# A change to a kernel

A Trainium2 kernel in Tile for eight cores. Each change is traced through the code before it is run; then its result is given, and at the end why.

## The inputs

From the reference program:

~~~python
D_MODEL = 2048
BATCH = 1
SEQ = 512
DEPTH = 1
CTX_LEN = 256
GRID_W = 64
N_MIXERS = 2
N_HEADS = 16
HEAD_DIM = D_MODEL // N_HEADS
WIN_ROWS = 8
WIN_COLS = 16
Q_COLS = 16
K_COLS = Q_COLS + WIN_COLS
POOL_WINDOWS = (2, 4, 8, 16)
N_POOL_GROUPS = len(POOL_WINDOWS)
POOL_GROUP = D_MODEL // N_POOL_GROUPS
D_FF = -(-8 * D_MODEL // (3 * 256)) * 256
N_ADA = 6
LN_EPS = 1e-5
DN_ALPHA = (2 * DEPTH) ** 0.25
DN_BETA = (8 * DEPTH) ** -0.25
N_NA_LAYERS = len([i for i in range(DEPTH) if i % N_MIXERS == 0])
N_POOL_LAYERS = DEPTH - N_NA_LAYERS
kernel_name = "hybrid_natten_pool_deepnorm_dit"
_drawn_inputs = setup_float32
def setup_float32(seed: int = 0) -> dict:
    key = jax.random.key(0)
    ks = jax.random.split(key, 20)
    f32 = jnp.float32
    def nrm(k, shape, s):
        return jax.random.normal(k, shape, f32) * s
    v_scale = jnp.concatenate([jnp.ones((2 * D_MODEL,), f32), jnp.full((D_MODEL,), DN_BETA, f32)])
    return {
        "x": nrm(ks[0], (BATCH, SEQ, D_MODEL), 1.0),
        "c": nrm(ks[1], (BATCH, D_MODEL), 1.0),
        "ctx": nrm(ks[2], (BATCH, CTX_LEN, D_MODEL), 1.0),
        "c_ctx": nrm(ks[3], (D_MODEL,), 1.0),
        "ada_w": nrm(ks[4], (DEPTH, D_MODEL, N_ADA * D_MODEL), 0.5 * D_MODEL ** -0.5),
        "ada_b": nrm(ks[5], (DEPTH, N_ADA * D_MODEL), 0.02),
        "ln_mix_g": 1.0 + nrm(ks[6], (DEPTH, D_MODEL), 0.02),
        "ln_mix_b": nrm(ks[7], (DEPTH, D_MODEL), 0.02),
        "ln_ffn_g": 1.0 + nrm(ks[8], (DEPTH, D_MODEL), 0.02),
        "ln_ffn_b": nrm(ks[9], (DEPTH, D_MODEL), 0.02),
        "na_w_qkv": nrm(ks[10], (N_NA_LAYERS, D_MODEL, 3 * D_MODEL), D_MODEL ** -0.5) * v_scale,
        "na_w_o": nrm(ks[11], (N_NA_LAYERS, D_MODEL, D_MODEL), DN_BETA * D_MODEL ** -0.5),
        "na_rpb": nrm(ks[12], (N_NA_LAYERS, N_HEADS, 2 * WIN_ROWS - 1, 2 * WIN_COLS - 1), 0.1),
        "pool_w": nrm(ks[13], (N_POOL_LAYERS, N_POOL_GROUPS, POOL_GROUP, POOL_GROUP), DN_BETA * POOL_GROUP ** -0.5),
        "pool_scale": 1.0 + nrm(ks[14], (N_POOL_LAYERS, D_MODEL), 0.05),
        "ffn_w_in": nrm(ks[15], (DEPTH, D_MODEL, 2 * D_FF), D_MODEL ** -0.5),
        "ffn_w_out": nrm(ks[16], (DEPTH, D_FF, D_MODEL), DN_BETA * D_FF ** -0.5),
    }
def setup_float32(seed=0):
    import zlib
    import numpy as np
    out = dict(_drawn_inputs(seed))
    spreads = {}
    factors = {'ctx': 7.255,
     'c_ctx': 3.069,
     'ada_b': 6.55,
     'ln_mix_g': 2.779,
     'ln_mix_b': 2.808,
     'ln_ffn_g': 23.764,
     'ln_ffn_b': 22.959,
     'na_rpb': 200.0}
    for name, (base, spread) in spreads.items():
        noise = np.random.default_rng([zlib.crc32(name.encode()), seed]).standard_normal(out[name].shape)
        drawn = base * np.exp(spread * noise) if base else spread * noise
        out[name] = __import__('jax').numpy.asarray(drawn.astype(out[name].dtype))
    for name, factor in factors.items():
        out[name] = (out[name] * factor).astype(out[name].dtype)
    return out
def setup_inputs():
    return {k: jnp.asarray(v).astype(jnp.bfloat16) for k, v in setup_float32(0).items()}
~~~

## The kernel

This version passes the check below. Parts that the changes do not touch are left out, as marked.

~~~python
from contextlib import ExitStack
import concourse.bass as bass
from concourse import mybir
AXES = ("core_a", "core_b", "hbm")
GROUPS = [list(range(8))]
BF = mybir.dt.bfloat16
F32 = mybir.dt.float32
ACTF = mybir.ActivationFunctionType
ALU = mybir.AluOpType
ENG = mybir.EngineType
AX = mybir.AxisListType
ALPHA = 2.0 ** 0.25
EPS = 1e-5
NEG = -1e30
# ... lines 15 to 24 left out
def kernel(tc, ins, outs):
    nc = tc.nc
    out = outs[0]
    with ExitStack() as st:
        pp = st.enter_context(tc.sbuf_pool(name="persist", bufs=1))
        ps = st.enter_context(tc.psum_pool(name="psum", bufs=1))
        dp = st.enter_context(tc.tile_pool(name="dram", bufs=1, space=bass.MemoryType.DRAM))
        est = ExitStack()
        ep = est.enter_context(tc.sbuf_pool(name="early", bufs=1))
        def bank(shape, dt=F32, name="bk"):
            return ps.tile(shape, dt, tag="b", bufs=6, name=name)
        def abank(shape, dt=F32, name="ab"):
            return ps.tile(shape, dt, tag="a", bufs=2, name=name)
        st.enter_context(tc.manual_schedule(engines={ENG.PE, ENG.SP, ENG.Activation, ENG.DVE}))
        pid = nc.sync.partition_id()
        def xchg(dst, src, stream, **kw):
            with tc.collective(replica_groups=GROUPS, shared_outs=[dst], sems=1, stream=stream) as cc_:
                (recv,) = cc_.sems
                inc = cc_.remote_dma_broadcast_einops(dst, src, remote_sem=recv, **kw)
                cc_.wait_inc(recv, inc, acquire=[dst])
# ... lines 45 to 50 left out
        blkq = pp.tile([128, 128], F32, name="blkq")
        nblkq = pp.tile([128, 128], F32, name="nblkq")
# ... lines 53 to 59 left out
        nc.scalar.dma_start(out=c_sb[:, 0, :], in_=ins["c"][0].rearrange("(p t) -> p t", t=16))
        nc.scalar.dma_start(out=c_sb[:, 1, :], in_=ins["c_ctx"].rearrange("(p t) -> p t", t=16))
# ... lines 62 to 64 left out
        nc.gpsimd.affine_select(out=ident[:], in_=onesf[:], pattern=[[1, 128]], compare_op=ALU.is_equal,
                                fill=0.0, base=0, channel_multiplier=-1)
        nc.gpsimd.affine_select(out=anti[:], in_=onesf[:], pattern=[[1, 128]], compare_op=ALU.is_equal,
                                fill=0.0, base=-127, channel_multiplier=1)
        nc.gpsimd.affine_select(out=rep16[:], in_=onesf[0:16, :], pattern=[[0, 8], [1, 16]], compare_op=ALU.is_equal,
                                fill=0.0, base=0, channel_multiplier=-1)
        nc.gpsimd.affine_select(out=sel8[:], in_=onesf[0:8, :], pattern=[[0, 16], [1, 8]], compare_op=ALU.is_equal,
                                fill=0.0, base=0, channel_multiplier=-1)
        nc.gpsimd.affine_select(out=identf[:], in_=onesf[:], pattern=[[1, 128]], compare_op=ALU.is_equal,
                                fill=0.0, base=0, channel_multiplier=-1)
        nc.gpsimd.memset(blkq[:], 1.0 / D)
        nc.gpsimd.affine_select(out=blkq[:], in_=blkq[:], pattern=[[-8, 16], [0, 8]], compare_op=ALU.is_ge,
                                fill=0.0, base=0, channel_multiplier=1)
        nc.gpsimd.affine_select(out=blkq[:], in_=blkq[:], pattern=[[8, 16], [0, 8]], compare_op=ALU.is_ge,
                                fill=0.0, base=7, channel_multiplier=-1)
# ... lines 80 to 82 left out
        nc.gpsimd.tensor_scalar(nblkq[:], blkq[:], -1.0, None, ALU.mult)
        nc.gpsimd.memset(mk16[:], 0.0)
        for s, j in ((0, 0), (1, 1), (2, 3)):
            m = mk16[:, s, :]
            if j == 1:
                nc.gpsimd.affine_select(out=m, in_=m, pattern=[[1, 32]], compare_op=ALU.is_ge, fill=NEG,
                                        base=-15, channel_multiplier=1)
                nc.gpsimd.affine_select(out=m, in_=m, pattern=[[-1, 32]], compare_op=ALU.is_ge, fill=NEG,
                                        base=30, channel_multiplier=-1)
            elif j == 0:
                nc.gpsimd.affine_select(out=m, in_=m, pattern=[[1, 32]], compare_op=ALU.is_ge, fill=NEG,
                                        base=-7, channel_multiplier=1)
                nc.gpsimd.affine_select(out=m[:, 16:32], in_=m[:, 16:32], pattern=[[-1, 16]], compare_op=ALU.is_ge,
                                        fill=NEG, base=22 - 16, channel_multiplier=-1)
            else:
                nc.gpsimd.affine_select(out=m[:, 0:16], in_=m[:, 0:16], pattern=[[1, 16]], compare_op=ALU.is_ge,
                                        fill=NEG, base=-23, channel_multiplier=1)
                nc.gpsimd.affine_select(out=m, in_=m, pattern=[[-1, 32]], compare_op=ALU.is_ge, fill=NEG,
                                        base=38, channel_multiplier=-1)
        nc.scalar.dma_start(out=pad[0:15, :, 16:47], in_=ins["na_rpb"][0].rearrange("h d x -> d h x"))
        adaw = ins["ada_w"][0].rearrange("(p t) (s c) -> p t s c", t=16, s=6)
        adab = ins["ada_b"].rearrange("o (s c) -> o s c", s=6)
        cols = bass.ds(pid * 256, 256)
# ... lines 106 to 112 stand in the diff
            if i == 3:
                for u in range(2):
                    for s in range(2):
                        nc.sync.dma_start(out=ada1[6 + s][:, 2 * u:2 * u + 2],
                                          in_=adaw[:, 12 + 2 * u:14 + 2 * u, s, cols])
        xs = ep.tile([128, 4, 256], BF, name="xs")
        cs = ep.tile([128, 2, 256], BF, name="cs")
        abrow = pp.tile([1, 6, 256], BF, name="abrow")
        load_ada1(0)
        nc.sync.dma_start(out=xs[:], in_=ins["x"][0].rearrange("(t p) d -> p t d", p=128)[:, :, cols])
        load_ada1(1)
        load_ada1(2)
        nc.sync.dma_start(out=abrow[:], in_=adab[:, :, cols])
        load_ada1(3)
        wq_d = ins["na_w_qkv"][0].rearrange("(k p) (s c) -> k p s c", p=128, s=3)
        wqkv = ep.tile([128, KT, 3, 256], BF, name="wqkv")
        KORD = [2 * R + i for i in range(2) for R in range(8)]
        nc.sync.dma_start(out=cs[:], in_=ins["ctx"][0].rearrange("(t p) d -> p t d", p=128)[:, :, cols])
        scr = dp.tile([2, 16, 64], BF, name="scr")
        wload = [nc.sync.dma_start(out=wqkv[:, kt], in_=wq_d[kt, :, :, cols]) for kt in KORD]
        th = pp.tile([128, 2, 16], F32, name="th")
        nc.scalar.activation(th[:], c_sb[:], ACTF.Tanh, scale=0.5)
        nc.scalar.dma_start(out=scr[:].rearrange("h d x -> d h x"), in_=pad[:])
        sc = pp.tile([128, 16, 2], BF, name="sc")
# ... lines 137 to 144 stand in the diff
        for t in range(16):
            for s in range(2):
                for i in range(2):
                    nc.tensor.matmul(pm[:, s, i], ada1[2 * (t // 4) + s][:, t % 4, i * 128:(i + 1) * 128], sc[:, t, :],
                                     start=first, stop=False, skip_group_check=True)
                    first = False
            if t == 7:
                for i in range(2):
                    for q in range(4):
                        nc.tensor.transpose(pts[i][:, q * 128:(q + 1) * 128], xs[:, q, i * 128:(i + 1) * 128],
                                            ident[:])
        for s in range(2):
            for i in range(2):
                nc.tensor.matmul(pm[:, s, i], abrow[:, s, i * 128:(i + 1) * 128], ones_row[:, 0:2],
                                 start=False, stop=True, skip_group_check=True)
        hx = [ep.tile([128, 8, 512], BF, name=f"hx{i}") for i in range(2)]
        hxc = [ep.tile([128, 8, 256], BF, name=f"hxc{i}") for i in range(2)]
        hm = [ep.tile([128, 512], BF, name=f"hm{i}") for i in range(2)]
        hc = [ep.tile([128, 256], BF, name=f"hc{i}") for i in range(2)]
        def x_send(i):
# ... lines 165 to 167 left out
            nc.scalar.copy(ho[:, 4:8], pi[:, 4:8])
            xchg(hx[i][:], hm[i][:], "j2" if i else "j0", repeat="R p f -> S p R f")
        x_send(0)
        mods = pp.tile([128, 8], F32, name="mods")
        mod = pp.tile([128, 8, 8], F32, name="mod")
        nc.scalar.copy(mods[:, 0:4], pm[:, 0].rearrange("p i v -> p (i v)"))
        mop = nc.vector.tensor_scalar(mods[:, 4:8], pm[:, 1].rearrange("p i v -> p (i v)"), 1.0, None, ALU.add)
        tc.add_manual_dep(wload[1].ins, mop.ins.name,
                          mybir.DependencyInfo(mybir.DependencyClass.Sync, mybir.DependencyReason.DATA),
                          reason="weights behind the parameter gather")
        xchg(mod[:], mods[:], "j2", repeat="R p f -> S p R f")
        for i in range(2):
            for q in range(2):
                nc.tensor.transpose(pts[i][:, 512 + q * 128:640 + q * 128], cs[:, q, i * 128:(i + 1) * 128], ident[:])
        def warm(n, rhs=None):
            pw = abank([128, 512], name="pw")
            rhs = g2r[:, 0:2].rearrange("p t f -> p (t f)") if rhs is None else rhs
            for _ in range(n):
                nc.tensor.matmul(pw[:], ident[:], rhs, start=True, stop=True)
        warm(NWARM, xs[:, 0:2].rearrange("p t f -> p (t f)"))
# ... lines 188 to 204 stand in the diff
        for i in range(8):
            nc.sync.dma_start(out=wo[:, 2 * i:2 * i + 2],
                              in_=ins["na_w_o"][0].rearrange("(k p) c -> p k c", p=128)[:, 2 * i:2 * i + 2])
        xres = pp.tile([128, 4, 256], BF, name="xres")
        nc.sync.dma_start(out=xres[:], in_=ins["x"][0][bass.ds(pid * 64, 64), :].rearrange(
            "(j a) (q f) -> (a q) j f", j=4, q=8))
        win = pp.tile([128, KT, 2 * FF], BF, name="win")
        win_d = ins["ffn_w_in"][0].rearrange("(k p) (s c) -> k p s c", p=128, s=2)
        for u in range(2):
            for kt in range(KT):
                nc.sync.dma_start(out=win[:, kt, 352 * u:352 * u + 352],
                                  in_=win_d[kt, :, 0, bass.ds(pid * FF + 352 * u, 352)])
                nc.sync.dma_start(out=win[:, kt, FF + 64 + 320 * u:FF + 384 + 320 * u],
                                  in_=win_d[kt, :, 1, bass.ds(pid * FF + 320 * u, 320)])
        nc.sync.dma_start(out=win[:, :, FF:FF + 64],
                          in_=win_d.rearrange("k p s c -> p k s c")[:, :, 1, bass.ds(pid * FF + 640, 64)])
        pmk = abank([128, 96], name="pmk")
# ... lines 222 to 253 stand in the diff
                    nc.tensor.matmul(pv[g // 2][:, g % 2], hx_k[:, g * 128:(g + 1) * 128], wqkv[:, kt, 2],
                                     start=s_ and g % 2 == 0, stop=e_, skip_group_check=True)
                if n_ == 2:
# ... lines 257 to 262 stand in the diff
            if n0 == 0:
                pkc = bank([128, 2, 256], name="pkc")
                pvc = bank([128, 2, 256], name="pvc")
            for n_ in range(n0, n0 + 8):
                kt = KORD[n_]
                s_, e_ = n_ == 0, n_ == KT - 1
                hc_k = hxc[kt % 2][:, kt // 2]
                sh_, sc_ = mods_of(kt, 1)
                nc.scalar.activation(hc_k, hc_k, ACTF.Identity, scale=sc_, bias=sh_)
                for h in range(2):
                    nc.tensor.matmul(pkc[:, h], wqkv[:, kt, 1, h * 128:(h + 1) * 128], hc_k, start=s_ and h == 0,
                                     stop=e_, skip_group_check=True)
                for g in range(2):
                    nc.tensor.matmul(pvc[:, g], hc_k[:, g * 128:(g + 1) * 128], wqkv[:, kt, 2],
                                     start=s_ and g == 0, stop=e_, skip_group_check=True)
        kT = pp.tile([128, 2, 512], BF, name="kT")
        kcT = pp.tile([128, 2, 256], BF, name="kcT")
        V = pp.tile([128, 4, 256], BF, name="V")
        Vm = pp.tile([128, 2, 256], BF, name="Vm")
        Vc = pp.tile([128, 2, 256], BF, name="Vc")
        nc.vector.tensor_copy(kT[:, 0], pk[0][:])
        nc.scalar.copy(kT[:, 1], pk[1][:])
        nc.vector.tensor_copy(kcT[:], pkc[:])
        nc.scalar.copy(V[:, 0:2], pv[0][:])
        nc.vector.tensor_copy(V[:, 2:4], pv[1][:])
        nc.scalar.copy(Vc[:], pvc[:])
        nc.gpsimd.tensor_copy(Vm[0:64, 0], V[0:64, 2])
        nc.gpsimd.tensor_copy(Vm[64:128, 0], V[64:128, 0])
        nc.gpsimd.tensor_copy(Vm[0:64, 1], V[0:64, 3])
# ... lines 292 to 310 stand in the diff
            s = bank([128, 512], name="sc_ps")
            qv = qT[:, h, j * 128:(j + 1) * 128]
            ko = kT[:, h].rearrange("p (o x) -> p o x", o=8)
            nc.tensor.matmul(s[:, 256:512], qv, kcT[:, h], start=True, stop=True)
            if j in (0, 3):
                o0 = 0 if j == 0 else 4
                nc.tensor.matmul(s[:, 0:256], qv, ko[:, o0:o0 + 4], start=True, stop=False)
            else:
                o0 = 1 if j == 1 else 3
                nc.tensor.matmul(s[:, 0:64], qv, ko[:, o0 + 3], start=True, stop=False)
                nc.tensor.matmul(s[:, 64:256], qv, ko[:, o0:o0 + 3], start=False, stop=False)
            sl = (0, 1, 1, 2)[j]
            nc.tensor.matmul(s[:, 0:256], anti[:], biast[:, h, sl].rearrange("p o x -> p (o x)"), start=False,
                             stop=True)
            ST[j, h] = s
            if post:
                att_p(j, h)
        def att_p(j, h):
# ... lines 329 to 335 stand in the diff
        def att_n(j, h):
            P, rs = ST[j, h]
            ri = pp.tile([128, 1], F32, tag="ri", bufs=4, name="ri")
            nc.vector.reciprocal(ri[:], rs[:])
            nc.vector.tensor_scalar(P[:], P[:], ri[:], None, ALU.mult)
        def att_t(j, h):
            P, rs = ST[j, h]
            pt = bank([128, 512], BF, name="ptp")
            for t in range(4):
                nc.tensor.transpose(pt[:, t * 128:(t + 1) * 128], P[:, t * 128:(t + 1) * 128], ident[:])
            PT = pp.tile([128, 512], BF, tag="PT", bufs=2, name="PT")
            nc.scalar.copy(PT[:], pt[:])
            ST[j, h] = PT
        def att_o(j, h):
            PT = ST.pop((j, h))
            hs = slice(h * 128, (h + 1) * 128)
            tl = [(V[:, 0, hs], V[:, 1, hs]), (Vm[:, 0, hs], V[:, 1, hs]), (Vm[:, 1, hs], V[:, 2, hs]),
                  (V[:, 2, hs], V[:, 3, hs])][j]
            po = bank([128, 128], name="po")
            vs = [tl[0], tl[1], Vc[:, 0, hs], Vc[:, 1, hs]]
            for t in range(4):
                nc.tensor.matmul(po[:], vs[t], PT[:, t * 128:(t + 1) * 128], start=t == 0, stop=t == 3)
# ... lines 358 to 369 stand in the diff
                                     stop=True)
        a2r = pp.tile([128, 2, 256], F32, name="a2r")
        g1r = pp.tile([128, 256], F32, name="g1r")
        g2r = pp.tile([128, 8, 256], BF, name="g2r")
        lnb = pp.tile([128, 4, 256], F32, name="lnb")
        lna = pp.tile([128, 2, 256], F32, name="lna")
        A2 = pp.tile([128, 256], F32, name="A2")
        B2 = pp.tile([128, 256], F32, name="B2")
# ... lines 378 to 386 stand in the diff
        def ln_vec():
            for i in range(2):
                pl = abank([128, 512], name="pl")
                nc.tensor.matmul(pl[:], sel8[:], lnv[:, 2 * i:2 * i + 2].rearrange("q s f -> q (s f)"), start=True,
                                 stop=True)
                nc.scalar.copy(lnb[:, 2 * i:2 * i + 2].rearrange("q s f -> q (s f)"), pl[:])
                if i == 0:
                    nc.vector.tensor_scalar(lna[:].rearrange("q s f -> q (s f)"), pl[:], ALPHA, None, ALU.mult)
        def ln_mods():
            nc.vector.tensor_tensor(A2[:], lnb[:, 0], a2r[:, 1], ALU.mult)
            nc.vector.tensor_tensor(B2[:], lnb[:, 1], a2r[:, 1], ALU.mult)
            nc.vector.tensor_tensor(B2[:], B2[:], a2r[:, 0], ALU.add)
        oTr, ysd = {}, {}
        yrec = [pp.tile([128, 2, 256], BF, name=f"yr{i}") for i in range(2)]
        def gather_o(j):
            oTr[j] = pp.tile([128, 8, 256], BF, tag="oTr", bufs=2, name="oTr")
            xchg(oTr[j][:], oTs[j][:].rearrange("p h t -> p (h t)"), f"j{j}", repeat="R p f -> S p R f")
        def wo_j(j):
            py = bank([128, 256], name="py")
            for k in range(KT):
                nc.tensor.matmul(py[:], oTr[j][:, k // 2, (k % 2) * 128:(k % 2 + 1) * 128], wo[:, k], start=k == 0,
                                 stop=k == KT - 1)
# ... lines 409 to 454 stand in the diff
            else:
# ... lines 456 to 476 stand in the diff
            nc.gpsimd.tensor_tensor(out=rstd[:], in0=ve[:], in1=neghalf[:, 0:1], op=ALU.pow)
            LN[key] = (t, mv, rstd)
        def ln_out(key, nj, outs_):
            t, mv, rstd = LN[key]
            us = {}
            for n_, (dst, g, b) in enumerate(outs_):
                for jj in range(nj):
                    u = pp.tile([128, 256], F32, tag=f"lnu{n_}", bufs=2, name="lnu")
# ... lines 485 to 491 stand in the diff
            ln_in(("m", j), yrec[hf][:, jj:jj + 1], 1, xres[:, j:j + 1], ALPHA)
        def ln1_b(j):
            ln_stat(("m", j), 1)
        def ln1_c(j):
            h2b[j] = pp.tile([128, 1, 256], BF, tag="h2b", bufs=2, name="h2b")
            ln_out(("m", j), 1, [(h2b[j], A2[:], B2[:])])
        def ln1_d(j):
            hf, jj = j // 2, j % 2
            pt = abank([128, 2, 128], BF, name="pth")
            for i in range(2):
                nc.tensor.transpose(pt[:, i], h2b[j][:, 0, i * 128:(i + 1) * 128], ident[:])
            hs = pp.tile([128, 2, 8, 16], BF, tag="hs", bufs=2, name="hs")
            nc.scalar.copy(hs[:].rearrange("p i q a -> p i a q"), pt[:].rearrange("p i (a q) -> p i a q", q=8))
            xchg(h2r[hf][:, jj].rearrange("p R i q a -> p R (i q a)"), hs[:].rearrange("p i q a -> p (i q a)"),
                 f"j{j}", repeat="R p f -> S p R f")
# ... lines 507 to 522 stand in the diff
        for m in range(6):
            r0 = m * 128 if m < 5 else FF - 128
            for s in range(4):
                nc.sync.dma_start(out=wout[:, m, s * 512:(s + 1) * 512],
                                  in_=wout_d[r0:r0 + 128, s * 512:(s + 1) * 512])
        x1a = [lp.tile([128, 2, 256], F32, name=f"x1{i}") for i in range(2)]
        h2r = [lp.tile([128, 2, 8, 2, 8, 16], BF, name=f"h2r{i}") for i in range(2)]
        aT = [lp.tile([128, 6, 2, 8, 16], BF, name=f"aT{i}") for i in range(2)]
        for i in range(2):
            nc.vector.memset(aT[i][0:64, 5], 0.0)
        def ffn_in(hf, m):
            pg = bank([128, 2, 256], name="pg")
            sg = lp.tile([128, 256], F32, tag="sg", bufs=2, name="sg")
            def rhs(kt):
                return h2r[hf][:, :, :, kt % 2, kt // 2]
            if m < 5:
                for s in range(2):
                    c0 = (0, FF + 64)[s] + m * 128
                    for kt in range(KT):
                        nc.tensor.matmul(pg[:, s], win[:, kt, c0:c0 + 128], rhs(kt), start=kt == 0, stop=kt == KT - 1)
                nc.scalar.activation(sg[:], pg[:, 0], ACTF.Silu)
                nc.vector.tensor_tensor(aT[hf][:, m].rearrange("p j R a -> p (j R a)"), sg[:], pg[:, 1], ALU.mult)
            else:
                for kt in range(KT):
                    nc.tensor.matmul(pg[:, 0], win[:, kt, 640:768], rhs(kt), start=kt == 0, stop=kt == KT - 1)
# ... lines 548 to 554 stand in the diff
            cut = [(0, 512), (512, 512), (1024, 512)] + ([(1536, 256), (1792, 256)] if j == 3 else [(1536, 512)])
            for c0, w in cut:
                po = bank([128, w], name="po2")
                for m in range(6):
                    nc.tensor.matmul(po[:], aT[hf][:, m, jj].rearrange("p R a -> p (R a)"), wout[:, m, c0:c0 + w],
                                     start=m == 0, stop=m == 5)
                nc.vector.tensor_tensor(y2[:].rearrange("p q f -> p (q f)")[:, c0:c0 + w], po[:],
                                        g2r[:].rearrange("p q f -> p (q f)")[:, c0:c0 + w], ALU.mult)
            rc = lp.tile([128, 8, 256], BF, tag="rc", bufs=2, name="rc")
            xchg(rc[:], y2[:], f"j{j}", rearrange="R (S a) q f -> S (a q) R f")
            y2r[j] = rc
        oview = out[0].rearrange("(R j a) (q f) -> j (a q) R f", R=8, j=4, q=8)
        def fin_a(j, on_pe):
            hf, jj = j // 2, j % 2
            if on_pe:
                pr = bank([128, 1, 256], name="pr")
                nc.tensor.matmul(pr[:, 0], identf[:], x1a[hf][:, jj], start=True, stop=False)
                for R in range(8):
                    nc.tensor.matmul(pr[:, 0], ident[:], y2r[j][:, R], start=False, stop=R == 7)
                ln_in(("f", j), pr, 1, None, 1.0)
            else:
                pr = lp.tile([128, 1, 256], F32, tag="prs", bufs=1, name="prs")
                nc.vector.tensor_reduce(pr[:, 0], y2r[j][:].rearrange("p R f -> p f R"), AX.X, ALU.add)
                ln_in(("f", j), pr, 1, x1a[hf][:, jj:jj + 1], 1.0)
# ... lines 579 to 610 stand in the diff
        gather_o(3)
        ln1_e(0)
        ln1_e(1)
        ffn_in(0, 2)
        wo_j(2)
        wo_j(3)
        ln1_a(2)
        ffn_in(0, 3)
        ln1_b(2)
        ln1_c(2)
        ln1_a(3)
        ffn_in(0, 4)
        ln1_d(2)
        ln1_b(3)
        ln1_c(3)
        ffn_in(0, 5)
        ln1_d(3)
        ln1_e(2)
        ln1_e(3)
        ffn_out(0)
        ffn_out(1)
        ffn_in(1, 0)
        ffn_in(1, 1)
        fin_a(0, False)
        ffn_in(1, 2)
        fin_b(0)
        fin_a(1, False)
        ffn_in(1, 3)
        ffn_in(1, 4)
        fin_b(1)
        ffn_in(1, 5)
        ffn_out(2)
        ffn_out(3)
        fin_a(2, True)
# ... lines 645 to 647 stand in the diff
~~~

## The check

Each version is built for the chip and then run in the instruction-level simulator with its race detector on. The run must end, and the outputs must be finite and agree with the reference within bounds. A version can fail by a data race, a semaphore race, a deadlock, NaN or inf, wrong values, a read of memory that it has not written, or a refusal by the build. The simulator fills memory that was never written with NaN and refuses most reads of bytes that still belong to an earlier tile. Tile gives a tile its slot at its first write; tiles of one tag take their slots in the order in which the code first writes them, while other ready work may be reordered; a deadlock over slots is found when the kernel is built.

## Change 1, to the kernel above

~~~diff
--- before.py
+++ after.py
@@ -106,7 +106,7 @@
         ada1 = []
         def load_ada1(i):
             for s in range(2):
-                t = ep.tile([128, 4, 256], BF, tag="ada", bufs=14, name="ada1")
+                t = ep.tile([128, 4, 256], BF, tag="ada", bufs=12, name="ada1")
                 if i < 3:
                     nc.sync.dma_start(out=t[:], in_=adaw[:, 4 * i:4 * i + 4, s, cols])
                 ada1.append(t)
@@ -137,8 +137,12 @@
         s1 = pp.tile([128, 2, 16], F32, name="s1")
         nc.vector.scalar_tensor_tensor(s1[:], th[:], 1.0, c_sb[:], ALU.add, ALU.mult)
         nc.vector.tensor_scalar(sc[:].rearrange("p t v -> p v t"), s1[:], 0.5, None, ALU.mult)
-        scr_b = ep.tile([128, 16, 128], BF, name="scr_b")
-        nc.vector.tensor_copy(scr_b[:], sc[:, :, 0:1].to_broadcast([128, 16, 128]))
+        scf = pp.tile([128, 16], F32, name="scf")
+        nc.vector.tensor_scalar(scf[:], s1[:, 0], 0.5, None, ALU.mult)
+        onesb = pp.tile([128, 128], BF, name="onesb")
+        nc.gpsimd.memset(onesb[:], 1.0)
+        scr_b = ep.tile([128, 6, 128], BF, name="scr_b")
+        nc.vector.tensor_copy(scr_b[:], sc[:, 10:16, 0:1].to_broadcast([128, 6, 128]))
         pm = abank([128, 2, 2, 2], name="pm")
         pts = [bank([128, 768], BF, name=f"pt{i}") for i in range(2)]
         first = True
@@ -188,17 +192,9 @@
         def c_send(i):
             (nc.scalar.copy if i else nc.vector.tensor_copy)(hc[i][:], pts[i][:, 512:768])
             xchg(hxc[i][:], hc[i][:], "j3" if i else "j1", repeat="R p f -> S p R f")
-        bt = pp.tile([128, 2, 512], BF, name="bt")
-        sap = scr[:]
-        for r in range(8):
-            src = bass.AP(sap.tensor, sap.offset + r * 64, [[1, 16], [1024, 2], [1, 512]])
-            nc.sync.dma_start(out=bt[16 * r:16 * r + 16], in_=src)
-        lnv = pp.tile([8, 4, 256], BF, name="lnv")
-        for i, n in enumerate(("ln_mix_g", "ln_mix_b", "ln_ffn_g", "ln_ffn_b")):
-            nc.sync.dma_start(out=lnv[:, i], in_=ins[n][0].rearrange("(q f) -> q f", q=8))
         ada2 = []
         for t in range(16):
-            a = ep.tile([128, 4, 256], BF, tag="ada", bufs=14, name="ada2")
+            a = ep.tile([128, 4, 256], BF, tag="ada", bufs=12, name="ada2")
             nc.sync.dma_start(out=a[:], in_=adaw[:, t, 2:6, cols])
             ada2.append(a)
         wo = pp.tile([128, KT, 256], BF, name="wo")
@@ -222,32 +218,59 @@
         nc.tensor.matmul(pmk[:], rep16[:], mk16[:].rearrange("c s k -> c (s k)"), start=True, stop=True)
         mk = pp.tile([128, 3, 32], BF, name="mk")
         nc.vector.tensor_copy(mk[:].rearrange("p s k -> p (s k)"), pmk[:])
-        biast = pp.tile([128, 2, 3, 4, 64], BF, name="biast")
-        OFF = (0, -8, -16)
-        for h in range(2):
-            btv = bt[:, h].rearrange("p (r x) -> p r x", x=64)
-            for s in range(3):
-                for (slot, ok, n) in (((0, 0, 4),) if s != 1 else ((0, 3, 1), (1, 0, 3))):
-                    x0 = 16 + OFF[s] + 8 * ok
-                    for u in range(n):
-                        nc.gpsimd.tensor_tensor(
-                            out=biast[:, h, s, slot + u].rearrange("p (r c) -> p r c", c=8),
-                            in0=btv[:, :, x0 + 8 * u:x0 + 8 * u + 8],
-                            in1=mk[:, s, 8 * (ok + u):8 * (ok + u) + 8].unsqueeze(1).to_broadcast([128, 8, 8]),
-                            op=ALU.add)
         pk = [bank([128, 512], name=f"pk{h}") for h in range(2)]
         pv = [bank([128, 2, 256], name=f"pv{g}") for g in range(2)]
         pkc = pvc = None
         def mods_of(kt, v):
             R, a = kt // 2, 2 * (kt % 2) + v
             return mod[:, R, a:a + 1], mod[:, R, 4 + a:5 + a]
+        bt = pp.tile([128, 2, 512], BF, name="bt")
+        lnv = pp.tile([8, 4, 256], BF, name="lnv")
+        biast = pp.tile([128, 2, 3, 4, 64], BF, name="biast")
+        def bias_tiles():
+            sap = scr[:]
+            for r in range(8):
+                src = bass.AP(sap.tensor, sap.offset + r * 64, [[1, 16], [1024, 2], [1, 512]])
+                nc.scalar.dma_start(out=bt[16 * r:16 * r + 16], in_=src)
+            for i, n in enumerate(("ln_mix_g", "ln_mix_b", "ln_ffn_g", "ln_ffn_b")):
+                nc.scalar.dma_start(out=lnv[:, i], in_=ins[n][0].rearrange("(q f) -> q f", q=8))
+            OFF = (0, -8, -16)
+            for h in range(2):
+                btv = bt[:, h].rearrange("p (r x) -> p r x", x=64)
+                for s in range(3):
+                    for (slot, ok, n) in (((0, 0, 4),) if s != 1 else ((0, 3, 1), (1, 0, 3))):
+                        x0 = 16 + OFF[s] + 8 * ok
+                        for u in range(n):
+                            nc.gpsimd.tensor_tensor(
+                                out=biast[:, h, s, slot + u].rearrange("p (r c) -> p r c", c=8),
+                                in0=btv[:, :, x0 + 8 * u:x0 + 8 * u + 8],
+                                in1=mk[:, s, 8 * (ok + u):8 * (ok + u) + 8].unsqueeze(1).to_broadcast([128, 8, 8]),
+                                op=ALU.add)
+        NDV = 10
+        acc = ep.tile([128, 1024], F32, name="acc")
+        accb = ep.tile([128, 1024], BF, name="accb")
+        def ada2_dve(t):
+            w = ada2[t][:].rearrange("p s c -> p (s c)")
+            if t == 0:
+                nc.vector.tensor_scalar(acc[:], w, scf[:, t:t + 1], None, ALU.mult)
+            else:
+                dst = accb if t == NDV - 1 else acc
+                nc.vector.scalar_tensor_tensor(dst[:], w, scf[:, t:t + 1], acc[:], ALU.mult, ALU.add)
         for n0 in (0, 8):
+            if n0:
+                for n_ in range(8, 16):
+                    hx_k = hx[1][:, n_ - 8]
+                    sh_, sc_ = mods_of(KORD[n_], 0)
+                    nc.vector.tensor_scalar(hx_k, hx_k, sc_, sh_, ALU.mult, ALU.add)
+                for t in range(NDV):
+                    ada2_dve(t)
             for n_ in range(n0, n0 + 8):
                 kt = KORD[n_]
                 s_, e_ = n_ == 0, n_ == KT - 1
                 hx_k = hx[kt % 2][:, kt // 2]
                 sh_, sc_ = mods_of(kt, 0)
-                nc.vector.tensor_scalar(hx_k, hx_k, sc_, sh_, ALU.mult, ALU.add)
+                if n0 == 0:
+                    nc.vector.tensor_scalar(hx_k, hx_k, sc_, sh_, ALU.mult, ALU.add)
                 for h in range(2):
                     nc.tensor.matmul(pk[h][:], wqkv[:, kt, 1, h * 128:(h + 1) * 128], hx_k, start=s_, stop=e_)
                 for g in range(4):
@@ -257,6 +280,7 @@
                     c_send(0)
                 elif n_ == 3:
                     x_send(1)
+                    bias_tiles()
                 elif n_ == 5:
                     c_send(1)
                     del pts[:]
@@ -292,19 +316,27 @@
         nc.gpsimd.tensor_copy(Vm[64:128, 1], V[64:128, 1])
         qT = pp.tile([128, 2, 512], BF, name="qT")
         SCL = 128.0 ** -0.5
-        def q_head(hf, h):
-            pq = bank([128, 256], name="pq") if hf else abank([128, 256], name="pq")
-            for n_, kt in enumerate(KORD):
+        pqs = {}
+        def q_unit(hf, h, u):
+            if u == 0:
+                pqs[hf, h] = abank([128, 256], name="pq")
+            pq = pqs[hf, h]
+            for n_ in range(4 * u, 4 * u + 4):
+                kt = KORD[n_]
                 nc.tensor.matmul(pq[:], wqkv[:, kt, 0, h * 128:(h + 1) * 128],
                                  hx[kt % 2][:, kt // 2, hf * 256:(hf + 1) * 256], start=n_ == 0, stop=n_ == KT - 1)
-            for jj in range(2):
-                j = 2 * hf + jj
-                qo = qT[:, h, j * 128:(j + 1) * 128].rearrange("p (r o c) -> p o r c", r=8, o=2)
-                qi = pq[:, jj * 128:(jj + 1) * 128].rearrange("p (o r c) -> p o r c", r=8, o=2)
-                if jj == 0:
-                    nc.scalar.mul(qo, qi, SCL)
-                else:
-                    nc.vector.tensor_scalar(qo, qi, SCL, None, ALU.mult)
+            if u == 3:
+                for jj in range(2):
+                    j = 2 * hf + jj
+                    qo = qT[:, h, j * 128:(j + 1) * 128].rearrange("p (r o c) -> p o r c", r=8, o=2)
+                    qi = pq[:, jj * 128:(jj + 1) * 128].rearrange("p (o r c) -> p o r c", r=8, o=2)
+                    if jj == 0:
+                        nc.scalar.mul(qo, qi, SCL)
+                    else:
+                        nc.vector.tensor_scalar(qo, qi, SCL, None, ALU.mult)
+        def q_head(hf, h):
+            for u in range(4):
+                q_unit(hf, h, u)
         oTs = [pp.tile([128, 2, 128], BF, name=f"oTs{j}") for j in range(4)]
         ST = {}
         def att_s(j, h, post=True):
@@ -329,7 +361,7 @@
             s = ST[j, h]
             nm = pp.tile([128, 1], F32, tag="nm", bufs=4, name="nm")
             nc.vector.tensor_reduce(nm[:], s[:], AX.X, ALU.max, negate=True)
-            P = pp.tile([128, 512], BF, tag="P", bufs=3, name="P")
+            P = pp.tile([128, 512], BF, tag="P", bufs=4, name="P")
             rs = pp.tile([128, 1], F32, tag="rs", bufs=4, name="rs")
             nc.scalar.activation(P[:], s[:], ACTF.Exp, bias=nm[:], accum_out=rs[:])
             ST[j, h] = (P, rs)
@@ -358,12 +390,14 @@
             nc.vector.tensor_copy(oTs[j][:, h], po[:])
         psm = [None, None]
         def ada2_unit(t):
-            if t == 0:
+            if t == NDV:
                 psm[:] = [abank([128, 512], name=f"a2{i}") for i in range(2)]
             for i in range(2):
-                nc.tensor.matmul(psm[i][:], scr_b[:, t], ada2[t][:, 2 * i:2 * i + 2].rearrange("p s c -> p (s c)"),
-                                 start=t == 0, stop=False)
+                nc.tensor.matmul(psm[i][:], scr_b[:, t - NDV], ada2[t][:, 2 * i:2 * i + 2].rearrange("p s c -> p (s c)"),
+                                 start=t == NDV, stop=False)
             if t == 15:
+                for i in range(2):
+                    nc.tensor.matmul(psm[i][:], onesb[:], accb[:, 512 * i:512 * i + 512], start=False, stop=False)
                 for i in range(2):
                     nc.tensor.matmul(psm[i][:], ones_row[:],
                                      abrow[:, 2 + 2 * i:4 + 2 * i].rearrange("p s c -> p (s c)"), start=False,
@@ -378,9 +412,9 @@
         def ada2_send():
             a2s = pp.tile([16, 2, 256], F32, name="a2s")
             g2s = pp.tile([128, 256], BF, name="g2s")
+            nc.scalar.copy(g1r[:], psm[0][:, 0:256])
             nc.vector.tensor_copy(a2s[:, 0], psm[0][0:16, 256:512])
             nc.vector.tensor_scalar(a2s[:, 1], psm[1][0:16, 0:256], 1.0, None, ALU.add)
-            nc.scalar.copy(g1r[:], psm[0][:, 0:256])
             nc.scalar.copy(g2s[:], psm[1][:, 256:512])
             xchg(a2r[:], a2s[:], "j2", repeat="R a s f -> S (a R) s f")
             xchg(g2r[:], g2s[:], "j3", repeat="R p f -> S p R f")
@@ -409,46 +443,51 @@
             ysd[j] = pp.tile([128, 256], BF, tag="ysd", bufs=2, name="ysd")
             nc.vector.tensor_tensor(ysd[j][:], py[:], g1r[:], ALU.mult)
             xchg(yrec[j // 2][:, j % 2], ysd[j][:], f"j{j}", rearrange="R (S a) f -> S (a R) f")
-        q_head(0, 0)
-        q_head(0, 1)
         A = [(0, 0), (0, 1), (1, 0), (1, 1)]
         B = [(2, 0), (2, 1), (3, 0), (3, 1)]
-        U = iter(range(16))
-        def fill(n):
-            for _ in range(n):
-                t = next(U, None)
-                if t is not None:
-                    ada2_unit(t)
+        q_head(0, 0)
+        ln_vec()
+        q_head(0, 1)
         att_s(*A[0])
-        fill(1)
+        ada2_unit(10)
+        ada2_unit(11)
         att_s(*A[1])
         att_n(*A[0])
-        fill(3)
+        ada2_unit(12)
+        ada2_unit(13)
         att_t(*A[0])
         att_s(*A[2])
         att_n(*A[1])
-        fill(2)
+        ada2_unit(14)
+        ada2_unit(15)
+        ada2_send()
         att_t(*A[1])
         att_o(*A[0])
         att_s(*A[3])
         att_n(*A[2])
-        fill(2)
+        q_unit(1, 0, 0)
+        q_unit(1, 0, 1)
         att_t(*A[2])
         att_o(*A[1])
         gather_o(0)
         att_n(*A[3])
-        fill(2)
+        q_unit(1, 0, 2)
+        q_unit(1, 0, 3)
         att_t(*A[3])
         att_o(*A[2])
-        fill(2)
+        q_unit(1, 1, 0)
         att_o(*A[3])
         gather_o(1)
-        fill(16)
-        ada2_send()
+        q_unit(1, 1, 1)
+        q_unit(1, 1, 2)
         wo_j(0)
+        ln_mods()
+        q_unit(1, 1, 3)
+        est.close()
         LN = {}
         def ln_in(key, y_ap, nj, res, alpha):
-            stt = pp.tile([128, 2, nj], F32, tag=f"lns{nj}", bufs=2, name="lns")
+            st0 = pp.tile([128, 1], F32, tag="lns0", bufs=2, name="lns0")
+            st1 = pp.tile([128, 1], F32, tag="lns1", bufs=2, name="lns1")
             sq = pp.tile([128, nj, 256], BF, tag=f"lnq{nj}", bufs=1, name="lnq")
             if res is None:
                 t = y_ap
@@ -456,21 +495,20 @@
                 t = pp.tile([128, nj, 256], F32, tag=f"lnt{nj}", bufs=2, name="lnt")
             for jj in range(nj):
                 if res is None:
-                    nc.vector.tensor_reduce(stt[:, 0, jj:jj + 1], t[:, jj], AX.X, ALU.add)
+                    nc.vector.tensor_reduce(st0[:], t[:, jj], AX.X, ALU.add)
                 else:
                     nc.vector.scalar_tensor_tensor(t[:, jj], res[:, jj], alpha, y_ap[:, jj], ALU.mult, ALU.add,
-                                                   accum_out=stt[:, 0, jj:jj + 1])
-                nc.scalar.activation(sq[:, jj], t[:, jj], ACTF.Square, accum_out=stt[:, 1, jj:jj + 1])
-            LN[key] = (t, stt)
+                                                   accum_out=st0[:])
+                nc.scalar.activation(sq[:, jj], t[:, jj], ACTF.Square, accum_out=st1[:])
+            LN[key] = (t, st0, st1)
         def ln_stat(key, nj):
-            t, stt = LN[key]
+            t, st0, st1 = LN[key]
             pst = abank([128, 3], name="pst")
             nc.tensor.matmul(pst[:, 2:3], epsr[:], onef[:], start=True, stop=False, skip_group_check=True)
-            nc.tensor.matmul(pst[:, 0:1], nblkq[:], stt[:, 0], start=False, stop=True, skip_group_check=True)
-            nc.tensor.matmul(pst[:, 1:3], blkq[:], stt[:].rearrange("p s j -> p (s j)"), start=False, stop=True,
-                             skip_group_check=True)
-            mv = pp.tile([128, 3], F32, tag="lnm", bufs=2, name="lnm")
-            nc.vector.tensor_copy(mv[:], pst[:])
+            nc.tensor.matmul(pst[:, 0:1], nblkq[:], st0[:], start=False, stop=True, skip_group_check=True)
+            nc.tensor.matmul(pst[:, 1:2], blkq[:], st0[:], start=False, stop=True, skip_group_check=True)
+            nc.tensor.matmul(pst[:, 2:3], blkq[:], st1[:], start=False, stop=True, skip_group_check=True)
+            mv = pst
             ve = pp.tile([128, 1], F32, tag="lnve", bufs=2, name="lnve")
             nc.vector.scalar_tensor_tensor(ve[:], mv[:, 0:1], mv[:, 1:2], mv[:, 2:3], ALU.mult, ALU.add)
             rstd = pp.tile([128, 1], F32, tag="lnr", bufs=2, name="lnr")
@@ -485,7 +523,9 @@
                     nc.vector.scalar_tensor_tensor(u[:], t[:, jj], mv[:, 0:1], g, ALU.add, ALU.mult)
                     us[jj] = u
                 for jj in range(nj):
-                    nc.vector.scalar_tensor_tensor(dst[:, jj], us[jj][:], rstd[:, jj:jj + 1], b, ALU.mult, ALU.add)
+                    op = nc.vector.scalar_tensor_tensor(dst[:, jj], us[jj][:], rstd[:, jj:jj + 1], b, ALU.mult,
+                                                        ALU.add)
+            return op
         h2b = {}
         def ln1_a(j):
             hf, jj = j // 2, j % 2
@@ -507,16 +547,11 @@
         def ln1_e(j):
             hf, jj = j // 2, j % 2
             ln_out(("m", j), 1, [(x1a[hf][:, jj:jj + 1], lna[:, 0], lna[:, 1])])
-        ln_vec()
-        ln_mods()
-        q_head(1, 0)
         ln1_a(0)
         wo_j(1)
         ln1_b(0)
         ln1_c(0)
         ln1_a(1)
-        q_head(1, 1)
-        est.close()
         lp = st.enter_context(tc.sbuf_pool(name="late", bufs=1, reuse_waits="tile"))
         wout = lp.tile([128, 6, D], BF, name="wout")
         wout_d = ins["ffn_w_out"][0]
@@ -548,7 +583,7 @@
                 nc.scalar.activation(sg[64:128], pg[0:64, 0], ACTF.Silu)
                 nc.vector.tensor_tensor(aT[hf][64:128, m].rearrange("p j R a -> p (j R a)"), sg[64:128],
                                         pg[64:128, 0], ALU.mult)
-        y2r = {}
+        y2r, fins = {}, {}
         def ffn_out(j):
             hf, jj = j // 2, j % 2
             y2 = lp.tile([128, 8, 256], BF, tag="y2", bufs=2, name="y2")
@@ -579,32 +614,34 @@
         def fin_b(j):
             ln_stat(("f", j), 1)
             ob = lp.tile([128, 1, 256], BF, tag="ob", bufs=2, name="ob")
-            ln_out(("f", j), 1, [(ob, lnb[:, 2], lnb[:, 3])])
+            obop = ln_out(("f", j), 1, [(ob, lnb[:, 2], lnb[:, 3])])
             fin = lp.tile([128, 8, 256], BF, tag="fin", bufs=2, name="fin")
             xchg(fin[:], ob[:, 0], f"j{j}", repeat="R p f -> S p R f")
-            nc.sync.dma_start(out=oview[j], in_=fin[:])
+            fins[j] = (obop, nc.sync.dma_start(out=oview[j], in_=fin[:]))
+        att_s(*B[0], post=False)
         ln1_d(0)
+        att_s(*B[1], post=False)
         ln1_b(1)
-        att_s(*B[0], post=False)
+        att_p(*B[0])
         ln1_c(1)
-        att_p(*B[0])
-        att_s(*B[1])
+        att_s(*B[2], post=False)
         ln1_d(1)
-        warm(5)
+        att_p(*B[1])
         att_n(*B[0])
-        att_s(*B[2])
+        att_s(*B[3], post=False)
+        att_p(*B[2])
         att_n(*B[1])
+        att_t(*B[0])
+        att_p(*B[3])
+        att_n(*B[2])
         ffn_in(0, 0)
-        att_t(*B[0])
         att_t(*B[1])
         att_o(*B[0])
-        att_s(*B[3])
-        att_n(*B[2])
-        ffn_in(0, 1)
+        att_n(*B[3])
         att_t(*B[2])
         att_o(*B[1])
         gather_o(2)
-        att_n(*B[3])
+        ffn_in(0, 1)
         att_t(*B[3])
         att_o(*B[2])
         att_o(*B[3])
@@ -645,3 +682,6 @@
         fin_b(2)
         fin_a(3, True)
         fin_b(3)
+        tc.add_manual_dep(fins[2][1].ins, fins[3][0].ins.name,
+                          mybir.DependencyInfo(mybir.DependencyClass.Sync, mybir.DependencyReason.DATA),
+                          reason="store behind the last gather")
~~~

### Trace

1. The hunks, in order.
   - Tag "ada" (early pool) goes from `bufs=14` to 12.
   - `scf` (F32) and `onesb` (BF) are new, and `scr_b` shrinks to six columns (t 10 to 15).
   - The `bt` and `lnv` loads leave the SP queue and, with the `biast` adds, move into `bias_tiles()`, called at `n_ == 3` on the Activation queue.
   - `acc`, `accb` and `ada2_dve` accumulate t 0 to 9 on DVE, and the second half of the `hx[1]` modulation is hoisted.
   - `q_head` is split into `q_unit`, always in tag "a".
   - Tag "P" goes from 3 to 4 buffers.
   - `ada2_unit` starts at t = 10 and adds an `onesb`/`accb` matmul.
   - `g1r` is copied first, and the first attention sequence is reordered.
   - `ln_in` uses `st0` and `st1`. In `ln_stat`, `mv` becomes `pst` (PSUM tag "a").
   - `ln_out` returns its last op. `est.close()` and `ln_vec`/`ln_mods` move earlier.
   - The B sequence is reordered, and a manual dependency joins `fins[2]` to `fins[3]`.

2. Tag "ada". `ada1` has 8 tiles and `ada2` has 16. `ada2[0..3]` take free slots, and `ada2[4..11]` take those of `ada1`, freed by the `pm` matmuls. `ada2[12..15]` need four more. Can SP block for ever at `ada2[12]`? Its slot is freed by `ada2_dve(0)`, which needs `ada2[0]` (loaded), `scf`, and, ahead of it on DVE, the hoisted `hx[1]` modulation. That modulation needs `x_send(1)` and `mod`. The weights `wqkv` precede `ada2` on SP. Before the change, `ada2[14]` waited for `ada2_unit(0)`, a PE instruction that also comes after the use of `hx[1]`, so no new kind of edge appears. The helper that issues the exchange is not printed. No cycle shows.

3. Arithmetic of the split sum. `c_sb` uses `(p t)` with t = 16, and `adaw` uses the same split, so `acc[p]` sums `scf[p,t] * w[p,t]`. `s1[:, 0]` is the v = 0 row of `[128, 2, 16]`. Trip t = 0 writes all of `acc`, t = 5 updates it, and t = 9 writes `accb`. `onesb` then sums over partitions. PE units 10 to 15 read `scr_b[:, 0..5]`, built from `sc[:, 10:16]`. Every t is counted once, and `start=t == NDV` opens each bank.

4. Hoisted modulation. `KORD[8..15]` is 1, 3, ..., 15, so `kt // 2` is 0 to 7, equal to `n_ - 8`. The in-loop op is guarded by `n0 == 0`. Each block is modulated once, before its matmuls.

5. `bias_tiles`. The `bt` loads read `scr`, written earlier from `pad` on the same queue; Tile has to supply the completion wait for that DRAM tile, as both go through its tensor. The largest index is 448 + 15 + 1024 + 511 = 1998, under 2048. `mk` is written before the call, and `biast` is first read in `att_s`. `lnv` is loaded before `ln_vec`. Closed.

6. Space. Early loses 4096 (ada) and 2560 (`scr_b`) and gains 6144 (`acc`, `accb`): net -512 bytes. Persist gains 1024 (P), 256 (`onesb`) and 64 (`scf`) plus small statistics. The net is about +0.8 KiB. Several constant tiles are declared in left-out lines, so the total cannot be formed.

7. `ada2_send` and tag "a". The two `psm` tiles hold both "a" slots from unit 10 to the copies in `ada2_send`. Only "b" tiles are opened in between (`att_s`, `att_t`, `att_o`). The copies come before `q_unit(1, 0, 0)` opens `pq`, so the slots come back. `pq(1,1)` takes the second. `est.close()` follows `q_unit(1, 1, 3)`, the last read of `wqkv` and `hx`.

8. `ln_stat` operands. `nc.vector.scalar_tensor_tensor(ve[:], mv[:, 0:1], mv[:, 1:2], mv[:, 2:3], ...)` has tensor inputs `mv[:, 0:1]` and `mv[:, 2:3]`. With `mv = pst`, both are in PSUM. The Trainium skill's PSUM page says a VectorE instruction may take at most one tensor input from PSUM; given two, the second reads as zeros with no error reported. So the E[x²] + eps term would be lost on the chip, leaving `ve` at minus the squared mean, and `pow` of it is not a valid inverse deviation. Whether the builder refuses the pair is not stated. This is a real fault, either as a refusal or as bad numbers.

9. Lifetime of `pst`. Formerly `mv` was an SBUF copy and `pst` was freed at once. Now `LN[key] = (t, mv, rstd)` keeps the PSUM tile, and `ln_out` reads `mv[:, 0:1]` each time. For the mixer norm it is read twice: in `ln1_c(j)` and in `ln1_e(j)`, which writes `x1a`. Does the slot come back in time? Tag "a" has `bufs=2`, and a release waits for all accessors.

10. Tag "a" by hand after `pq(1,1)`:
   - `ln1_b(0)`: `pst0` takes one slot, held until `ln1_e(0)`.
   - `ln1_d(0)`: `pth0` takes the other, freed by the `hs` copy.
   - `ln1_b(1)`: `pst1` takes that one, held until `ln1_e(1)`.
   - `ln1_d(1)`: `pth1` needs a third, and both are held.

   `ln1_e(0)` and `ln1_e(1)` stand after `gather_o(3)`, well after `ln1_d(1)`.

11. Could DVE reach `ln1_e(0)` while PE waits? PE and DVE are both in `manual_schedule`, so they keep code order. After `ln1_d(1)` PE has `att_s(*B[3], post=False)`. DVE, before `ln1_e(0)`, has `att_p(*B[3])`, whose `tensor_reduce` reads the scores of `att_s(*B[3])`. PE's `pth1` transpose waits for `ln1_e(0)`, `ln1_e(0)` stands behind `att_p(*B[3])`, and that waits for a PE matmul behind the transpose. The cycle is closed on every schedule. The order of slot reuse does not matter, since both slots are held.

12. Remaining places. `fin_a` and `fin_b` keep `pst` only within `fin_b`. The split statistics put `st0` in columns 0 and 1 and `st1` in column 2, onto the `epsr` start; that matches the old sums for nj = 1. The last dependency runs from an earlier store to a later DVE op, so it goes forward. P with 4 buffers covers the four B tiles, whose `att_p` calls all precede the third and fourth `att_t`.

13. Weighing. Two faults come from `mv = pst`. The slot cycle is certain from printed lines, and the build finds it when slots are scheduled, before any value is computed. The double PSUM read in `ve` would come first only if the builder refuses it when the instruction is made, and no printed line says so. Forecast: a deadlock over the two "a" slots at `ln1_d(1)`, with a build refusal as the alternative.

Verdict before the run: it deadlocks (chance of passing: 3 in 100).

### Result

The version deadlocked.

~~~text
concourse.bass_interp.DeadlockException: Deadlock detected!
Tile pth_1118 (needed by I-1119, InstMatmult from kernel.py::542) is waiting for a slot of tag 'a' of pool 'psum' (bufs=2); all of that tag's slots are held by pst_1022, pst_1096.
If the tiles on a line above must be live at the same time, raise bufs= for their tag or give some of them another tag.
~~~

## Trying a fix

Steps 9 to 11 found it: `pst_1022` and `pst_1096` hold both slots of tag 'a', so `pth_1118` gets none. `mv = pst` is the fault. Restoring the SBUF copy releases each bank early and also cures step 8's double PSUM input; all eight banks are already allotted.

~~~diff
--- before.py
+++ after.py
@@ -509,5 +509,6 @@
             nc.tensor.matmul(pst[:, 1:2], blkq[:], st0[:], start=False, stop=True, skip_group_check=True)
             nc.tensor.matmul(pst[:, 2:3], blkq[:], st1[:], start=False, stop=True, skip_group_check=True)
-            mv = pst
+            mv = pp.tile([128, 3], F32, tag="lnm", bufs=2, name="lnm")
+            nc.vector.tensor_copy(mv[:], pst[:])
             ve = pp.tile([128, 1], F32, tag="lnve", bufs=2, name="lnve")
             nc.vector.scalar_tensor_tensor(ve[:], mv[:, 0:1], mv[:, 1:2], mv[:, 2:3], ALU.mult, ALU.add)
~~~

Each `pst` now ends at its copy, which precedes the next transpose's wait. Two `lnm` buffers suffice: `ln1_e(0)` and `ln1_e(1)` stand before `ln1_b(2)`, and the same holds for the second pair. The copy takes only small SBUF space. The remaining risk is a fault the deadlock hid: the moved exchanges, or the last manual dependency, which closes no printed cycle in either direction. Chance of passing: 80 in 100.

The patched version passed the check.

The pass confirms the slot cure: `pst` is last read inside `ln_stat`. The same line mends step 8's double PSUM input at the printed place. As no run had that pair without the deadlock, and the patched version was not run on a chip, this second cure rests on the code. The patch cures the fault and gives up one part of the change, reading the statistics straight from PSUM. The SBUF total, the moved exchanges and the manual dependency built and passed.

## Why change 1 failed

A PSUM slot returns only after its tile's last access, under whatever name the tile was stored. It decides here because tag 'a' has `bufs=2` and `LN[key] = (t, mv, rstd)` carries `mv` on to the `ln_out` call of `ln1_e(j)`.

The kernel before the change kept the same late `ln1_e`. Its `nc.vector.tensor_copy(mv[:], pst[:])` into an SBUF tile protected it, since later readers held only an SBUF buffer.

On a chip. The build stops while the instructions are being ordered, so no program exists and nothing reaches a chip.

The trace in hindsight. The forecast was right. Steps 9 to 11 decided it: they found the holders, the waiting `pth` and the cycle through `att_p(*B[3])`, which the message does not spell out.

Step 1 is wrong to say that only "the second half of the `hx[1]` modulation" is hoisted: the loop over `n_` from 8 to 15 hoists all eight blocks of `hx[1]`, as step 4 has it.

Step 2 is false in "The helper that issues the exchange is not printed": `def xchg` is printed whole, and only the first lines of `x_send` are left out. Its count of slots stands: 4 free, 8 freed by `ada1`, 4 more freed by `ada2_dve`.

The fault of step 8 never showed in a run. The patched version lacks it, since `in0` and `in1` both lie in the SBUF `mv`. The result settles step 13's doubt about order: the deadlock was reported first.

Step 6 is wrong to count the statistics as a gain: `st0` and `st1` replace `stt`, and the "lnm" tiles go. Its estimate of about +0.8 KiB still holds.

Step 7 wrongly lists `att_o` among the tiles opened while `psm` is held, as the first `att_o` comes after `ada2_send()`. Its conclusion stands, since `att_s` and `att_t` open only "b" tiles there.

Step 12 calls the manual dependency a forward one, but its `reason="store behind the last gather"` and the like call with `wload[1]` make the store of `fins[2]` wait for the later DVE operation. That closes no cycle: nothing that this operation needs waits for the store.

To carry over. When a change replaces an SBUF copy by the PSUM tile itself, find the tile's last reader through every stored name, then count the live tiles of that tag against `bufs` up to that reader, and count the PSUM tensor inputs of each VectorE instruction that now reads it.
